# A change to a kernel

A Trainium2 kernel in raw Bass. Each change is traced through the code before it is run; then its result is given, and at the end why.

## The inputs

From the reference program:

~~~python
D_MODEL = 1024
BATCH = 1
SEQ = 1024
DEPTH = 1
DEC_BATCH = 8
DEC_SEQ = 4
PAST_LEN = 1024
PAGE_SIZE = 128
NSA_HEADS = 8
NSA_GROUPS = 2
NSA_HPG = NSA_HEADS // NSA_GROUPS
HEAD_DIM = 64
CMP_STRIDE = 16
CMP_LEN = 2 * CMP_STRIDE
CMP_HID = HEAD_DIM
SLC_BLOCK = 64
N_SEL = 16
WINDOW = 512
Q_BLOCK = 128
GLA_HEADS = 4
GLA_DK = 64
GLA_DV = 128
GLA_GATE_RANK = 16
GLA_TAU = 16.0
GLA_CHUNK = 64
D_FF = -(-8 * D_MODEL // (3 * 256)) * 256
EPS = 1e-6
NSA_Q = NSA_HEADS * HEAD_DIM
NSA_KV = 2 * NSA_GROUPS * HEAD_DIM
NSA_GATE = 3 * NSA_HEADS
GLA_QK = GLA_HEADS * GLA_DK
GLA_V = GLA_HEADS * GLA_DV
SPLIT_SIZES = (NSA_Q, NSA_KV, NSA_KV, NSA_KV, NSA_GATE, GLA_QK, GLA_QK, GLA_V, GLA_GATE_RANK, GLA_V, 2 * D_MODEL)
SPLIT_POINTS = tuple(int(s) for s in np.cumsum(SPLIT_SIZES)[:-1])
D_IN = sum(SPLIT_SIZES)
kernel_name = 'hybrid_nsa_gla_adaln_decoder_step'
~~~

The reference program's inputs, by name, type and shape:

~~~text
x_prompt: float32 [1, 1024, 1024]
x_sample: float32 [8, 4, 1024]
cache_cmp_kv: float32 [1, 80, 128, 2, 2, 64]
cache_slc_kv: float32 [1, 80, 128, 2, 2, 64]
state_win_kv: float32 [1, 8, 512, 2, 2, 64]
state_gla: float32 [1, 8, 4, 64, 128]
page_table: int32 [8, 8]
c_prompt: float32 [1, 1024]
c_sample: float32 [8, 1024]
w_ada: float32 [1, 1024, 6144]
b_ada: float32 [1, 6144]
g_pre_mix: float32 [1, 1024]
g_post_mix: float32 [1, 1024]
w_in: float32 [1, 1024, 4904]
cmp_w1_k: float32 [1, 2048, 64]
cmp_b1_k: float32 [1, 64]
cmp_w2_k: float32 [1, 64, 64]
cmp_pe_k: float32 [1, 32, 64]
cmp_w1_v: float32 [1, 2048, 64]
cmp_b1_v: float32 [1, 64]
cmp_w2_v: float32 [1, 64, 64]
cmp_pe_v: float32 [1, 32, 64]
w_gla_a2: float32 [1, 16, 256]
b_gla_a: float32 [1, 256]
gla_norm_g: float32 [1, 128]
w_nsa_o: float32 [1, 512, 1024]
w_gla_o: float32 [1, 512, 1024]
w_out: float32 [1, 1024, 1024]
g_pre_ffn: float32 [1, 1024]
g_post_ffn: float32 [1, 1024]
w_ff_gate: float32 [1, 1024, 2816]
w_ff_up: float32 [1, 1024, 2816]
w_ff_down: float32 [1, 2816, 1024]
~~~

## The kernel

This version passes the check below. Parts that the changes do not touch are left out, as marked.

~~~python
from contextlib import ExitStack
import numpy as np
import concourse.bacc as bacc
import concourse.bass as bass
from concourse import mybir
from concourse.bass_utils import run_bass_kernel_spmd
F32 = mybir.dt.float32
I32 = mybir.dt.int32
ALU = mybir.AluOpType
ACT = mybir.ActivationFunctionType
X = mybir.AxisListType.X
P = 128
D = 1024
KD = D // P
SEQ = 1024
QT = SEQ // P
NB = 8
DS = 4
ST = NB * DS
T = SEQ + ST
TT = QT + 1
# ... lines 22 to 66 left out
def allocate(nc, ctx):
# ... lines 68 to 71 left out
    def sem(name):
        return nc.alloc_semaphore(name)
    m.sb, m.sem = sb, sem
    m.ps = ctx.enter_context(nc.psum_tensor("ps", [P, 8, 512], F32))
    m.ring = sb("ring", [P, SLOTS, KD, P])
    m.hT = sb("hT", [P, KD, T])
    WORK = 4352
    sizes = [ZU * T, GH * T, TT * GH * GDV, TT * 2 * GD, WORK]
# ... lines 80 to 83 left out
    m.vg = m.big[:, at[2]:at[3]].rearrange("p (i h v) -> p i h v", i=TT, h=GH)
    m.vtm = m.big[:, at[3]:at[4]].rearrange("p (i b c) -> p i b c", i=TT, b=2)
# ... lines 86 to 119 left out
def w_block(w, col, rows=D, n=P):
    return w.rearrange("(k p) n -> p k n", p=P)[:, :rows // P, col:col + n]
# ... lines 122 to 126 left out
        ins = pe.matmul(out, w[:, k, :], rhs(k), start=first and k == 0, stop=last and k == nk - 1)
# ... lines 128 to 138 left out
        ins = pe.matmul(m.ps[0:NCOND, 7, 0:2 * P], m.cT[:, k, :], m.ring[:, 2 * pair:2 * pair + 2, k, :],
                        start=k == 0, stop=k == KD - 1)
# ... lines 141 to 143 left out
        ins = pe.transpose(m.ps[:, 7, 256 + c * NCOND:256 + (c + 1) * NCOND], m.ada_rows[:, c * P:(c + 1) * P],
                           m.ident[0:NCOND, 0:NCOND])
# ... lines 146 to 165 left out
def load_first_layer(sp, w, to, g, done):
    r = slice(64 * g, 64 * g + 64)
# ... lines 168 to 182 left out
def stage_prepare(m, I, O):
    nc, ps = m.nc, m.ps
    xs = m.zT[:, 0:9, 0:D]
    rows = m.work[:, 0:P]
# ... lines 187 to 189 left out
    ss, ms, rec, rstd = (m.work[:, 3432 + 16 * i:3432 + 16 * i + TT] for i in range(4))
# ... lines 191 to 209 left out
    groups = [(j, h) for h in range(2) for j in range(KD)]
    NP = NB // 2
    hf = m.hT[:, :, :].rearrange("p a b -> p (a b)")
# ... lines 213 to 217 left out
    with nc.Block() as block:
        @block.sync
        def _(sp):
            sp.dma_start(m.pt[:, :], I["page_table"].rearrange("b j -> (b j)").unsqueeze(0)).then_inc(pt_in, 16)
            for r0, a, n in ((V_BADA, I["b_ada"], 48), (V_GPRE, I["g_pre_mix"], 8), (V_GPOST, I["g_post_mix"], 8),
                             (V_GPRE2, I["g_pre_ffn"], 8), (V_GPOST2, I["g_post_ffn"], 8)):
                sp.dma_start(rows[r0:r0 + n, :], a.rearrange("o (a b) -> (o a) b", b=P)).then_inc(vec_in, 16)
            sp.dma_start(rows[V_GNORM:V_GNORM + 1, :], I["gla_norm_g"]).then_inc(vec_in, 16)
            for half in range(2):
                c = slice(half * HD, (half + 1) * HD)
                sp.dma_start(rows[V_B1K:V_B1K + 1, c], I["cmp_b1_k"]).then_inc(vec_in, 16)
                sp.dma_start(rows[V_B1V:V_B1V + 1, c], I["cmp_b1_v"]).then_inc(vec_in, 16)
# ... lines 230 to 251 left out
        def _(pool):
# ... lines 253 to 257 left out
            for i, w in enumerate((w1[0], m.w2[:, 0:1, :])):
# ... lines 259 to 272 left out
        def _(pe):
            pe.wait_ge(id0, 2)
            pe.wait_ge(vec_in, 16 * 14)
            pe.transpose(ps[:, 6, 0:V_N], rows[0:V_N, :], m.ident[0:V_N, 0:V_N])
# ... lines 277 to 333 left out
            for g, (j, half) in enumerate(groups):
# ... lines 335 to 348 left out
        def _(act):
            for kv, (wa, wb) in enumerate((("cmp_w1_k", "cmp_w2_k"), ("cmp_w1_v", "cmp_w2_v"))):
# ... lines 351 to 390 left out
            act.activation(rstd, rec, ACT.Sqrt).then_inc(sqrt_done, 1)
            act.wait_ge(sqrt_done, 1)
            for i in range(0, TT, 2):
# ... lines 394 to 396 left out
            for g, (j, half) in enumerate(groups):
                if g % 2 == 0:
                    act.wait_ge(xT_done, g + 1)
                    act.activation(m.hT[:, j, half * 512:(half + 1) * 512], ps[:, g % 4, :], ACT.Identity,
                                   bias=m.modT[:, SH1 + j, 0:1], scale=m.modT[:, SC1 + j, 0:1]).then_inc(ev_act, 1)
        @block.vector
        def _(dve):
# ... lines 404 to 447 left out
            dve.wait_ge(sq_done, TT)
            dve.tensor_scalar(ms, ss, 1.0 / D, EPS, ALU.mult, ALU.add).then_inc(ms_done, 1)
            dve.wait_ge(ms_done, 2)
            dve.reciprocal(rec, ms).then_inc(ms_done, 1)
            write(1, NP - 1)
            dve.wait_ge(sqrt_done, 1)
            for i in range(1, TT, 2):
# ... lines 455 to 457 left out
            for g, (j, half) in enumerate(groups):
                if g % 2 == 1:
                    dve.wait_ge(xT_done, g + 1)
                    dve.tensor_scalar(m.hT[:, j, half * 512:(half + 1) * 512], ps[:, g % 4, :],
# ... lines 462 to 464 left out
            hs = m.hT[:, :, SEQ:T].rearrange("p j (b s) -> p j b s", s=DS)
# ... lines 466 to 477 left out
def stage_project(m, I, O):
    nc, ps = m.nc, m.ps
# ... lines 480 to 493 left out
    def stores(i):
        n = P if i < QT else ST
        def rows(name, half):
# ... lines 497 to 502 left out
        out = [(rows("cmp", 0), kst[0:n, i % 2, 0]), (rows("cmp", 1), kst[0:n, i % 2, 3]),
               (rows("slc", 0), kst[0:n, i % 2, 1]), (rows("slc", 1), m.vtm[0:n, i, 0, :])]
        if i >= QT - WIN // P:
            out += [(rows("win", 0), kst[0:n, i % 2, 2]), (rows("win", 1), m.vtm[0:n, i, 1, :])]
        return out
    stored = [16 * sum(len(stores(j)) for j in range(i % 2, i + 1, 2)) for i in range(TT)]
    with nc.Block() as block:
        @block.sync
        def _(sp):
# ... lines 512 to 520 left out
            for i in range(TT):
# ... lines 522 to 525 left out
            for i in (TT - 2, TT - 1):
                sp.wait_ge(rows_out[i % 2], stored[i])
# ... lines 528 to 536 left out
        def _(pe):
            def unit(it, s):
                for n in range(NN):
                    pe.wait_ge(bank_free[3 * s + n], it + 1)
                    ins = product(pe, ps[:, 3 * s + n, 0:NW], m.ring[:, s],
                                  lambda k: m.hT[:, k, n * NW:(n + 1) * NW])
# ... lines 543 to 554 left out
            for n in range(NN):
                pe.wait_ge(bank_free[n], ZU // 2 + 1)
                ins = product(pe, ps[0:56, n, 0:NW], narrow, lambda k: m.hT[:, k, n * NW:(n + 1) * NW])
# ... lines 558 to 561 left out
            for i in range(TT):
                n = P if i < QT else ST
                tok = slice(i * P, i * P + n)
# ... lines 565 to 568 left out
                for c, t in enumerate((Z_KC, Z_KS, Z_KW, Z_VC)):
                    ins = pe.transpose(ps[0:n, b, c * P:(c + 1) * P], m.zT[:, t, tok], m.ident[:, :])
                ins.then_inc(tposed, 1)
                for c, t in enumerate((Z_VS, Z_VW)):
# ... lines 573 to 585 left out
        def _(act):
# ... lines 587 to 596 left out
            for i in range(TT):
                n = P if i < QT else ST
                act.wait_ge(tposed, 3 * i + 1)
                if i >= 2:
                    act.wait_ge(rows_out[i % 2], stored[i - 2])
# ... lines 602 to 604 left out
        def _(dve):
# ... lines 606 to 618 left out
            for i in range(TT):
# ... lines 620 to 632 left out
    ins = pool.affine_select(out=ap, in_=ap, compare_op=ALU.is_ge, fill=0.0, base=base, pattern=pattern,
                             channel_multiplier=mult)
    return ins
def stage_gla(m, I, O):
    nc, ps = m.nc, m.ps
# ... lines 638 to 659 left out
    ss, ms, rec, rstd = (W[:, 64 * i:64 * i + TT * GH] for i in range(4))
# ... lines 661 to 666 left out
    d_ready, e_ready, m_done, own = (m.sem("decay_exponents"), m.sem("decay_factors"), m.sem("operands_decayed"),
# ... lines 668 to 675 left out
    scaled = m.sem("gla_scaled")
    w1_zero, w1_in = m.sem("first_layer_zeroed"), m.sem("first_layer_in")
    w1k = first_layer_in_ring(m)
    with nc.Block() as block:
# ... lines 680 to 741 left out
        def _(pe):
            pe.wait_ge(a2_in, 32)
            for i in range(TT):
# ... lines 745 to 757 left out
            for p in range(2):
# ... lines 759 to 772 left out
                def scores(i):
                    for hh in range(2):
                        r = slice(64 * hh, 64 * hh + 64)
                        tok = slice(i * P, (i + 1) * P)
# ... lines 777 to 779 left out
                def sums(i):
                    for hh in range(2):
                        r = slice(64 * hh, 64 * hh + 64)
# ... lines 783 to 802 left out
                for hh in range(2):
                    r = slice(64 * hh, 64 * hh + 64)
# ... lines 805 to 813 left out
                for hh in range(2):
                    r = slice(64 * hh, 64 * hh + 64)
# ... lines 816 to 826 left out
            for i in range(TT):
                n = P if i < QT else ST
                pe.wait_ge(scaled, i + 1)
# ... lines 830 to 835 left out
        def _(act):
# ... lines 837 to 847 left out
            for p in range(2):
# ... lines 849 to 864 left out
                for c in range(2):
                    for g in range(2):
                        r = slice(64 * c, 64 * c + 64)
# ... lines 868 to 871 left out
            for i in range(TT):
# ... lines 873 to 877 left out
            act.wait_ge(nrm, TT + 2)
            act.activation(rstd, rec, ACT.Sqrt).then_inc(sq, 1)
            act.wait_ge(sq, TT + 1)
            for i in range(TT):
# ... lines 882 to 886 left out
        def _(dve):
            steps = [0]
            def chain(ins):
                steps[0] += 1
                ins.then_inc(own, 1)
                dve.wait_ge(own, steps[0])
# ... lines 893 to 907 left out
            for p in range(2):
# ... lines 909 to 942 left out
                for j in range(2 * QT):
                    dve.wait_ge(kv_mm, 2 * QT * p + j + 1)
                    for hh in range(2):
                        r = slice(64 * hh, 64 * hh + 64)
# ... lines 947 to 987 left out
            for i in range(TT):
# ... lines 989 to 992 left out
            dve.wait_ge(nrm, TT)
            dve.tensor_scalar(ms, ss, 1.0 / GDV, EPS, ALU.mult, ALU.add).then_inc(nrm, 1)
            dve.wait_ge(nrm, TT + 1)
            dve.reciprocal(rec, ms).then_inc(nrm, 1)
            dve.wait_ge(sq, TT + 1)
            for i in range(TT):
                n = P if i < QT else ST
                dve.tensor_tensor(m.vg[0:n, i], m.vg[0:n, i],
                                  rstd[0:n, i * GH:(i + 1) * GH].unsqueeze(2).to_broadcast([n, GH, GDV]),
                                  ALU.mult).then_inc(scaled, 1)
def stage_compress(m, I, O):
    nc, ps = m.nc, m.ps
# ... lines 1005 to 1058 left out
def stage_samples(m, I, O):
    nc, ps = m.nc, m.ps
    W, tail = m.work, m.tail
    RB = 2 * HP * DS
# ... lines 1063 to 1082 left out
    on, gt = W[:, 2400:2528], W[:, 2528:2592]
# ... lines 1084 to 1092 left out
    k_mm, s_mm, s_ok, ex, r_ok, i_mm = (m.sem("key_tiles_scored"), m.sem("scores_summed"), m.sem("scores_masked"),
# ... lines 1094 to 1109 left out
    with nc.Block() as block:
# ... lines 1111 to 1150 left out
        def _(pe):
# ... lines 1152 to 1179 left out
            for r, (q, br) in enumerate(seq):
                rows = lambda b: slice(RB * b, RB * b + RB)
                qcols = lambda b: Qf[:, (BQ * q + b) * RB:(BQ * q + b + 1) * RB]
                if br == 0:
                    for b in range(BQ):
                        ins = pe.matmul(ps[rows(b), 0, 0:63], qcols(b), m.ckT[:, 1 + BQ * q + b, 0:63], start=True, stop=True)
                    ins.then_inc(s_mm, 1)
                else:
                    turn_keys(q, br, 0)
                    for b in range(BQ):
# ... lines 1190 to 1195 left out
                        for c in range(KJ[br] // 4):
                            ins = pe.matmul(ps[rows(b), c, :], qcols(b), KT[n % 2][:, 512 * c:512 * (c + 1)], start=True,
# ... lines 1198 to 1204 left out
                if br == 0:
                    pe.wait_ge(r_ok, q + 1)
# ... lines 1207 to 1221 left out
                for b in range(BQ):
                    out = ps[rows(b), 2, 0:GD]
                    if br == 0:
                        ins = pe.matmul(out, PT[0:63, 0, rows(b)], m.cvt[0:63, 1 + BQ * q + b, :], start=True, stop=True)
                    else:
                        for j in range(KJ[br]):
                            pe.matmul(out, PT[:, j, rows(b)], kv[b][:, j, GD:2 * GD] if br == 1 else vw[:, b, j, :], start=j == 0, stop=False)
                        ins = pe.matmul(out, PT[0:ST, 8, rows(b)], m.vtm[0:ST, QT, br - 1, :], start=False, stop=True)
# ... lines 1230 to 1236 left out
        def _(act):
# ... lines 1238 to 1245 left out
            for r, (q, br) in enumerate(seq):
# ... lines 1247 to 1270 left out
        def _(dve):
            steps = [0]
            def chain(ins):
                steps[0] += 1
                ins.then_inc(c_own, 1)
                dve.wait_ge(c_own, steps[0])
            dve.wait_ge(c_pool, 11)
            for g in range(2):
                for h in range(HP):
                    r = slice(64 * g, 64 * g + 64)
# ... lines 1281 to 1299 left out
            for r, (q, br) in enumerate(seq):
# ... lines 1301 to 1323 left out
                chain(dve.reciprocal(rden, den))
                if br == 0:
                    dve.tensor_scalar(Pn[:, 0:63], S[:, 0:63], rden, None, ALU.mult).then_inc(r_ok, 1)
# ... lines 1327 to 1345 left out
                toks = slice(BQ * DS * q, BQ * DS * (q + 1))
                for g in range(2):
                    gr = slice(64 * g, 64 * g + 64)
# ... lines 1349 to 1361 left out
def stage_attention(m, I, O):
    nc, ps = m.nc, m.ps
# ... lines 1364 to 1389 left out
    o_ok, own, oT = m.sem("item_output_added"), m.sem("attention_vector_chain"), m.sem("attention_turned")
# ... lines 1391 to 1395 left out
    before = lambda w: w - 2 if w >= 2 else -1
    with nc.Block() as block:
# ... lines 1398 to 1401 left out
        def _(pool):
# ... lines 1403 to 1420 left out
            with pool.Fori(0, HP) as it:
                item(pool, qk, it, -1)
                for g in range(2):
                    r = slice(64 * g, 64 * g + 64)
# ... lines 1425 to 1541 left out
        def _(dve):
# ... lines 1543 to 1547 left out
            def chain(it, ins):
                step[0] += 1
                ins.then_inc(own, 1)
                dve.wait_ge(own, it * per + step[0])
# ... lines 1552 to 1573 left out
            def output(it, w):
                br, qt, g = items[w]
                if w == W0:
# ... lines 1577 to 1580 left out
                    chain(it, dve.reciprocal(fac16, den16))
# ... lines 1582 to 1590 left out
                else:
                    piece(dve, pv, it, p0[w] + npc[w] - 1)
                    item(dve, o_ok, it, w - 1)
                    chain(it, dve.reciprocal(rden, den[w % 4]))
# ... lines 1595 to 1615 left out
def stage_merge(m, I, O):
    nc, ps = m.nc, m.ps
# ... lines 1618 to 1622 left out
    r_sig, r_mul, r_ok = m.sem("r_sigmoid"), m.sem("r_silu"), m.sem("gla_gated")
# ... lines 1624 to 1637 left out
    with nc.Block() as block:
# ... lines 1639 to 1655 left out
        def _(pe):
            for u in range(GH):
                pe.wait_ge(m.w_in[u], 16 * (l0[u] + 1))
                for n in range(NN):
# ... lines 1660 to 1662 left out
                    ins = product(pe, ps[:, b, 0:NW], m.ring[:, u], lambda k: m.hT[:, k, n * NW:(n + 1) * NW])
# ... lines 1664 to 1668 left out
            pe.wait_ge(r_ok, 4 * NN)
            l1 = [l0[s] + (s < GH) for s in range(SLOTS)]
            with pe.Fori(0, KD // 2) as it:
                for jj in range(2):
# ... lines 1673 to 1675 left out
                    for n in range(NN):
                        t = 3 * jj + n
                        b = 4 * (t % 2)
                        tok = slice(n * NW, (n + 1) * NW)
                        pe.wait_ge(bank, it * 6 + (t + 1))
                        last = [product(pe, ps[:, b + c, 0:NW], m.ring[:, 3 * jj + c], lambda k: m.hT[:, k, tok])
# ... lines 1682 to 1701 left out
        def _(act):
            for u in range(GH):
                for n in range(NN):
                    b = 3 * (u % 2) + n
                    r_ready(act, u, n)
                    if u >= 2:
                        act.wait_ge(r_ok, 3 * (u - 2) + n + 1)
# ... lines 1709 to 1734 left out
        def _(pool):
            for u in range(GH):
                for n in range(NN):
# ... lines 1738 to 1740 left out
                    pool.tensor_tensor(og, og, rt[b], ALU.mult).then_inc(r_ok, 1)
# ... lines 1742 to 1752 left out
def stage_mix(m, I, O):
    nc, ps = m.nc, m.ps
    u0, l0 = m.used, m.loads
    R = m.rest
    rst, ones = R[:, 0:T], R[:, T:T + P]
# ... lines 1758 to 1761 left out
    xr = m.hT[:, :, :].rearrange("p k t -> p (k t)")[:, 0:QT * D].rearrange("p (i d) -> p i d", d=D)
    xs = m.vg[0:ST].rearrange("p i h v -> p (i h v)")[:, 0:D]
    x_in, summed, bank = m.sem("x_rows_in"), m.sem("mix_tile_summed"), [m.sem(f"mix_bank_free{b}") for b in range(6)]
    sq_ok, acc_ok, ss_mm, r_ok = m.sem("mix_squares"), m.sem("squares_added"), m.sem("mean_squares"), m.sem("rstd_steps")
    xT, x2_ok, sq2_ok = m.sem("x_turned"), m.sem("residual_ready"), m.sem("residual_squares")
    own, pre = m.sem("mix_vector_chain"), m.sem("mix_constants")
    n_ok = [m.sem("h_even_tiles_scaled"), m.sem("h_odd_tiles_scaled")]
    scaled, rt_ok, ss2_mm = m.sem("odd_tiles_scaled"), m.sem("roots_ready"), m.sem("residual_squares_summed")
    halves = [slice(0, 512), slice(512, T)]
    LAG = 5
    EARLY_ROOT = 12
    groups = [(h, k) for h in range(2) for k in range(KD)]
    G = len(groups)
    with nc.Block() as block:
        @block.sync
        def _(sp):
# ... lines 1778 to 1783 left out
            for hh in range(2):
                for c, w in enumerate(("w_ff_gate", "w_ff_up")):
                    sp.dma_start(m.ring[:, 2 + 2 * hh + c], w_block(I[w][0], hh * P)).then_inc(m.w_in[2 + 2 * hh + c], 16)
        @block.gpsimd
        def _(pool):
            pool.memset(ones, 1.0 / D).then_inc(pre, 1)
# ... lines 1790 to 1799 left out
            for g, (h, k) in enumerate(groups):
                if k % 2:
                    pool.wait_ge(rt_ok, h + 1)
                    v = m.x2T[:, k, 512 * h:512 * (h + 1)]
                    pool.tensor_tensor(v, v, rst[:, 512 * h:512 * (h + 1)], ALU.mult).then_inc(scaled, 1)
            for g, (h, k) in enumerate(groups):
                if k % 2:
                    pool.wait_ge(rt_ok, h + 3)
                    pool.wait_ge(x2_ok, g + 1)
                    pool.tensor_tensor(m.hT[:, k, 512 * h:512 * (h + 1)], m.x2T[:, k, 512 * h:512 * (h + 1)],
                                       rst[:, 512 * h:512 * (h + 1)], ALU.mult).then_inc(n_ok[1], 1)
        @block.tensor
        def _(pe):
# ... lines 1813 to 1821 left out
            pe.wait_ge(pre, 1)
# ... lines 1823 to 1830 left out
            pe.wait_ge(r_ok, 1)
            for i in range(G + LAG):
                if i < G:
                    h, k = groups[i]
# ... lines 1835 to 1844 left out
                if i >= LAG:
                    h, k = groups[i - LAG]
# ... lines 1847 to 1854 left out
        def _(act):
# ... lines 1856 to 1864 left out
            def root(n):
                r = rst[:, halves[n % 2]]
                act.wait_ge(r_ok, n + 2)
                act.activation(r, r, ACT.Sqrt).then_inc(rt_ok, 1)
            root(0)
            root(1)
            for g, (h, k) in enumerate(groups):
# ... lines 1872 to 1879 left out
            for g, (h, k) in enumerate(groups):
                if g == KD:
                    root(3)
                v = m.hT[:, k, 512 * h:512 * (h + 1)]
# ... lines 1884 to 1886 left out
        def _(dve):
            steps = [0]
            def chain(ins):
                steps[0] += 1
                ins.then_inc(own, 1)
                dve.wait_ge(own, steps[0])
# ... lines 1893 to 1901 left out
            for b in range(3):
                ins = dve.tensor_scalar(rst[:, b * NW:(b + 1) * NW], ps[:, b, 0:NW], EPS, None, ALU.add)
            ins.then_inc(r_ok, 1)
            dve.wait_ge(r_ok, 1)
            for r in halves:
                dve.reciprocal(rst[:, r], rst[:, r]).then_inc(r_ok, 1)
            def inverse(h):
                dve.wait_ge(ss2_mm, (KD, G + 1)[h])
                ins = dve.tensor_scalar(rst[:, 512 * h:512 * (h + 1)], ps[:, h, :], EPS, None, ALU.add)
                if h:
                    ins = dve.tensor_scalar(rst[:, SEQ:T], ps[:, 2, 0:ST], EPS, None, ALU.add)
                chain(ins)
                dve.reciprocal(rst[:, halves[h]], rst[:, halves[h]]).then_inc(r_ok, 1)
            v = m.x2T[:, :, SEQ:T]
            vb = v.rearrange("p k (b s) -> p k b s", s=DS)
            for g, (h, k) in enumerate(groups):
                t = m.x2T[:, k, 512 * h:512 * (h + 1)]
                dve.wait_ge(rt_ok, h + 1)
                if k % 2 == 0:
                    chain(dve.tensor_tensor(t, t, rst[:, 512 * h:512 * (h + 1)], ALU.mult))
                else:
                    dve.wait_ge(scaled, g // 2 + 1)
# ... lines 1924 to 1928 left out
            chain(dve.tensor_tensor(v, v, rst[:, SEQ:T].unsqueeze(1).to_broadcast([P, KD, ST]), ALU.mult))
# ... lines 1930 to 1932 left out
            def normalise(h):
                dve.wait_ge(rt_ok, h + 3)
                for k in range(0, KD, 2):
                    dve.tensor_tensor(m.hT[:, k, 512 * h:512 * (h + 1)], m.x2T[:, k, 512 * h:512 * (h + 1)],
                                      rst[:, 512 * h:512 * (h + 1)], ALU.mult).then_inc(n_ok[0], 1)
# ... lines 1938 to 1940 left out
            hs = m.hT[:, :, SEQ:T]
            hb = hs.rearrange("p k (b s) -> p k b s", s=DS)
            chain(dve.tensor_tensor(hs, v, rst[:, SEQ:T].unsqueeze(1).to_broadcast([P, KD, ST]), ALU.mult))
            chain(dve.tensor_tensor(hb, hb, per_batch(m, SC2), ALU.mult))
            dve.tensor_tensor(hb, hb, per_batch(m, SH2), ALU.add)
    m.used += KD
    m.loads = [l0[s] + (KD // 2 if s < 2 else 0) for s in range(SLOTS)]
def stage_ffn_up(m, I, O):
    nc, ps = m.nc, m.ps
    u0, l0 = m.used, m.loads
    R = m.rest
    sg = [R[:, NW * b:NW * (b + 1)] for b in range(6)]
    step_mm, sig, mid = m.sem("hidden_summed"), m.sem("hidden_sigmoid"), m.sem("hidden_silu")
    bank = m.sem("hidden_banks_free")
    IT = KF // 2
    with nc.Block() as block:
        @block.sync
        def _(sp):
            with sp.Fori(1, IT) as it:
                for hh in range(2):
                    for c, w in enumerate(("w_ff_gate", "w_ff_up")):
                        slot = 2 + 2 * hh + c
                        sp.wait_ge(m.w_used, it * 4 + (u0 + 2 * hh + c - 3))
                        sp.dma_start(m.ring[:, slot], dyn_block(I[w][0], it * 2 + hh)).then_inc(m.w_in[slot], 16)
            for u in range(2):
                for c in range(3):
                    slot = 3 * u + c
                    if slot >= 2:
                        sp.wait_ge(m.w_used, u0 + 2 * KF - 4 + slot - 2 + 1)
                    load_down(sp, m, I, u, c, slot)
        @block.tensor
        def _(pe):
            with pe.Fori(0, IT) as it:
                for hh in range(2):
                    for c in range(2):
                        pe.wait_ge(m.w_in[2 + 2 * hh + c], it * 16 + 16 * (l0[2 + 2 * hh + c] + 1))
                    for n in range(NN):
                        t = 3 * hh + n
                        pe.wait_ge(bank, it * 6 + (t + 1))
                        last = [product(pe, ps[:, 2 * n + c, 0:NW], m.ring[:, 2 + 2 * hh + c],
                                        lambda k: m.hT[:, k, n * NW:(n + 1) * NW]) for c in range(2)]
                        if n < NN - 1:
                            last[1].then_inc(step_mm, 1)
                        else:
                            for x in last:
                                x.then_inc(m.w_used, 1)
        @block.scalar
        def _(act):
            with act.Fori(0, IT) as it:
                for hh in range(2):
                    for n in range(NN):
                        if n < NN - 1:
                            act.wait_ge(step_mm, it * 4 + (2 * hh + n + 1))
                        else:
                            act.wait_ge(m.w_used, it * 4 + (u0 + 2 * hh + 2))
                        act.activation(sg[3 * hh + n], ps[:, 2 * n, 0:NW], ACT.Sigmoid).then_inc(sig, 1)
        @block.vector
        def _(dve):
            dve.sem_inc(bank, 3)
            with dve.Fori(0, IT) as it:
                for hh in range(2):
                    for n in range(NN):
                        t = 3 * hh + n
                        dve.wait_ge(sig, it * 6 + (t + 1))
                        dve.tensor_tensor(sg[t], sg[t], ps[:, 2 * n, 0:NW], ALU.mult).then_inc(mid, 1)
                        dve.wait_ge(mid, it * 6 + (t + 1))
                        dve.tensor_tensor(m.guT[:, bass.ds(it * 2 + hh, 1), n * NW:(n + 1) * NW],
                                          sg[t].unsqueeze(1), ps[:, 2 * n + 1:2 * n + 2, 0:NW], ALU.mult).then_inc(bank, 1)
    m.used += 2 * KF
    m.loads = [l0[s] + (IT if s >= 2 else 0) for s in range(SLOTS)]
DOWN = [(0, 8), (8, 16), (16, KF)]
def load_down(sp, m, I, u, c, slot):
    a, b = DOWN[c]
    v = I["w_ff_down"][0].rearrange("(k p) n -> p k n", p=P)[:, a:b, bass.ds(u * P, P)]
    sp.dma_start(m.ring[:, slot, 0:b - a, :], v).then_inc(m.w_in[slot], 16)
def stage_ffn_down(m, I, O):
    nc, ps = m.nc, m.ps
    u0, l0 = m.used, m.loads
    R = m.rest
    rst, ones = R[:, 0:T], R[:, T:T + P]
    sq = [R[:, T + P + NW * b:T + P + NW * (b + 1)] for b in range(4)]
    rows = [m.guT[:, 0:2, :].rearrange("p u t -> p (u t)")[:, D * i:D * (i + 1)] for i in range(2)]
# ... lines 2023 to 2032 stand in the diff
            with sp.Fori(1, KD // 2) as it:
                for u in range(2):
                    for c in range(3):
# ... lines 2036 to 2042 stand in the diff
                    sp.dma_start(O["y_s"].rearrange("b s d -> (b s) d"), rows[i % 4][0:ST, :]).then_inc(stored[i % 4], 16)
            for i in range(4):
                sp.wait_ge(stored[i], 16 * len(range(i, TT, 4)))
        @block.gpsimd
        def _(pool):
            pool.memset(ones, 1.0 / D).then_inc(pre, 1)
            pool.memset(m.acc[:, :], 0.0).then_inc(acc_ok, 1)
            pool.wait_ge(acc_ok, 1)
            pool.sem_inc(acc_ok, 1)
            with pool.Fori(0, KD // 2) as it:
                for t in range(6):
                    n = t % 3
                    a = m.acc[:, n * NW:(n + 1) * NW]
# ... lines 2056 to 2061 stand in the diff
                for s in range(2):
                    for c, (a, b) in enumerate(DOWN):
                        pe.wait_ge(m.w_in[3 * s + c], it * 16 + 16 * (l0[3 * s + c] + 1))
                        for n in range(NN):
                            if c == 0:
                                pe.wait_ge(bank[3 * s + n], it + 1)
                            ins = product(pe, ps[:, 3 * s + n, 0:NW], m.ring[:, 3 * s + c, 0:b - a],
                                          lambda k: m.guT[:, a + k, n * NW:(n + 1) * NW], first=c == 0, last=c == 2)
                            if c == 2 and n < NN - 1:
                                ins.then_inc(summed, 1)
                        ins.then_inc(m.w_used, 1)
            pe.wait_ge(pre, 1)
            pe.wait_ge(acc_ok, 2 + 3 * KD)
            for b in range(3):
                pe.wait_ge(bank[b], KD // 2 + 1)
                ins = pe.matmul(ps[:, b, 0:NW], ones, m.acc[:, b * NW:(b + 1) * NW], start=True, stop=True)
# ... lines 2078 to 2089 stand in the diff
                ins.then_inc(yT, 1)
        @block.scalar
        def _(act):
            with act.Fori(0, KD // 2) as it:
                for t in range(6):
                    s, n = t // 3, t % 3
                    if n < NN - 1:
                        act.wait_ge(summed, it * 4 + (2 * s + n + 1))
                    else:
# ... lines 2099 to 2114 stand in the diff
            def chain(ins):
                steps[0] += 1
                ins.then_inc(own, 1)
                dve.wait_ge(own, steps[0])
            for b in range(6):
                dve.sem_inc(bank[b], 1)
            with dve.Fori(0, KD // 2) as it:
                for t in range(6):
                    s, n = t // 3, t % 3
                    dve.wait_ge(sq_ok, it * 6 + (t + 1))
                    dve.tensor_copy(m.hT[:, bass.ds(it * 2 + s, 1), n * NW:(n + 1) * NW], ps[:, t:t + 1, 0:NW]).then_inc(
                        bank[t], 1)
# ... lines 2127 to 2143 stand in the diff
            fb = f.rearrange("p k (b s) -> p k b s", s=DS)
# ... lines 2145 to 2150 stand in the diff
        ("win_p", (1, 1, WIN, 2, 2, HD)), ("win_s", (1, NB, WIN, 2, 2, HD)),
        ("gla_p", (1, 1, GH, GDK, GDV)), ("gla_s", (1, NB, GH, GDK, GDV))]
STAGES = [stage_prepare, stage_project, stage_gla, stage_compress, stage_samples, stage_attention, stage_merge,
          stage_mix, stage_ffn_up, stage_ffn_down]
def build(nc, I, O, probe=None, upto=len(STAGES)):
    with ExitStack() as ctx:
        m = allocate(nc, ctx)
        m.n_pool = I["cache_cmp_kv"].shape[1]
        for stage in STAGES[:upto]:
            with nc.cleanup_on_exit():
                stage(m, I, O)
        if probe is not None:
            probe(m)
def kernel(**inputs):
    nc = bacc.Bacc("TRN2", target_bir_lowering=False, num_devices=1)
    arrays, I, O = {}, {}, {}
    for name, a in inputs.items():
        a = np.ascontiguousarray(a)
        arrays["in_" + name] = a
        I[name] = nc.dram_tensor("in_" + name, a.shape, mybir.dt.from_np(a.dtype), kind="ExternalInput").ap()
    for name, shape in OUTS:
        O[name] = nc.dram_tensor("out_" + name, shape, F32, kind="ExternalOutput").ap()
    build(nc, I, O)
    r = run_bass_kernel_spmd(nc, [arrays], core_ids=[0])
    return tuple(r.results[0]["out_" + name] for name, _ in OUTS)
~~~

## The check

Each version is built for the chip and then run in the instruction-level simulator with its race detector on. The run must end, and the outputs must be finite and agree with the reference within bounds. A version can fail by a data race, a semaphore race, a deadlock, NaN or inf, wrong values, a read of memory that it has not written, or a refusal by the build. The simulator fills memory that was never written with NaN and refuses most reads of bytes that still belong to an earlier tile.

## Change 1, to the kernel above

~~~diff
--- before.py
+++ after.py
@@ -2023,10 +2023,19 @@
     rows += [m.guT[:, 2:4, :].rearrange("p u t -> p (u t)")[:, D * i:D * (i + 1)] for i in range(2)]
     summed, bank = m.sem("f_tile_summed"), [m.sem(f"f_bank_free{b}") for b in range(6)]
     sq_ok, acc_ok, ss_mm, r_ok = m.sem("f_squares"), m.sem("f_squares_added"), m.sem("f_mean_squares"), m.sem("f_rstd_steps")
-    own, pre, y_ok, yT, y_row = m.sem("f_vector_chain"), m.sem("f_constants"), m.sem("y_ready"), m.sem("y_turned"), m.sem("y_rows")
+    own, pre, y_ok, yT = m.sem("f_vector_chain"), m.sem("f_constants"), m.sem("y_ready"), m.sem("y_turned")
+    y_row = [m.sem("y_left_rows_by_act"), m.sem("y_right_rows_by_act"), m.sem("y_right_rows_by_dve")]
+    rt_ok, scaled = m.sem("f_roots_ready"), m.sem("odd_f_tiles_scaled")
+    halves = [slice(0, 512), slice(512, T)]
     stored = [m.sem(f"y_stored{i}") for i in range(4)]
     groups = [(h, k) for h in range(2) for k in range(KD)]
     G = len(groups)
+    def rows_ready(e, i):
+        e.wait_ge(y_row[0], i + 1)
+        if i < QT // 2:
+            e.wait_ge(y_row[1], i + 1)
+        else:
+            e.wait_ge(y_row[2], i - QT // 2 + 1)
     with nc.Block() as block:
         @block.sync
         def _(sp):
@@ -2036,7 +2045,7 @@
                         sp.wait_ge(m.w_used, it * 6 + (u0 + 3 * u + c - 5))
                         load_down(sp, m, I, it * 2 + u, c, 3 * u + c)
             for i in range(TT):
-                sp.wait_ge(y_row, 2 * i + 2)
+                rows_ready(sp, i)
                 if i < QT:
                     sp.dma_start(O["y_p"][0, i * P:(i + 1) * P, :], rows[i % 4]).then_inc(stored[i % 4], 16)
                 else:
@@ -2056,6 +2065,11 @@
                     pool.wait_ge(sq_ok, it * 6 + (t + 1))
                     pool.wait_ge(acc_ok, it * 6 + (t + 2))
                     pool.tensor_tensor(a, a, sq[t % 4], ALU.add).then_inc(acc_ok, 1)
+            for g, (h, k) in enumerate(groups):
+                if k % 2:
+                    pool.wait_ge(rt_ok, h + 1)
+                    f = m.hT[:, k, 512 * h:512 * (h + 1)]
+                    pool.tensor_tensor(f, f, rst[:, 512 * h:512 * (h + 1)], ALU.mult).then_inc(scaled, 1)
         @block.tensor
         def _(pe):
             with pe.Fori(0, KD // 2) as it:
@@ -2078,12 +2092,12 @@
             ins.then_inc(ss_mm, 1)
             for b in range(3, 6):
                 pe.wait_ge(bank[b], KD // 2 + 1)
-            pe.wait_ge(r_ok, 3)
+            pe.wait_ge(r_ok, 1)
             for i in range(TT):
                 n = P if i < QT else ST
                 pe.wait_ge(y_ok, G // 2 * (i // 4 + 1) if i < QT else G + 1)
                 if i >= 4:
-                    pe.wait_ge(y_row, 2 * (i - 3))
+                    rows_ready(pe, i - 4)
                 for k in range(KD):
                     ins = pe.transpose(ps[0:n, 2 * (i % 4) + k // 4, (k % 4) * P:(k % 4 + 1) * P],
                                        m.x2T[:, k, i * P:i * P + n], m.ident[:, :])
@@ -2099,16 +2113,17 @@
                         act.wait_ge(m.w_used, it * 6 + (u0 + 3 * s + 3))
                     act.wait_ge(acc_ok, it * 6 + (t + 1))
                     act.activation(sq[t % 4], ps[:, t, 0:NW], ACT.Square).then_inc(sq_ok, 1)
-            act.wait_ge(r_ok, 2)
-            act.activation(rst, rst, ACT.Sqrt).then_inc(r_ok, 1)
+            for h, r in enumerate(halves):
+                act.wait_ge(r_ok, h + 2)
+                act.activation(rst[:, r], rst[:, r], ACT.Sqrt).then_inc(rt_ok, 1)
             for i in range(TT):
                 n = P if i < QT else ST
                 act.wait_ge(yT, i + 1)
                 if i >= 4:
                     act.wait_ge(stored[i % 4], 16 * (i // 4))
-                for c in range(2):
+                for c in range(2 if i < QT // 2 else 1):
                     act.activation(rows[i % 4][0:n, 512 * c:512 * (c + 1)], ps[0:n, 2 * (i % 4) + c, :], ACT.Copy).then_inc(
-                        y_row, 1)
+                        y_row[c], 1)
         @block.vector
         def _(dve):
             steps = [0]
@@ -2127,17 +2142,17 @@
             dve.wait_ge(ss_mm, 1)
             for b in range(3):
                 ins = dve.tensor_scalar(rst[:, b * NW:(b + 1) * NW], ps[:, b, 0:NW], EPS, None, ALU.add)
-                if b < 2:
-                    ins.then_inc(own, 1)
-                    steps[0] += 1
             ins.then_inc(r_ok, 1)
-            dve.wait_ge(own, steps[0])
             dve.wait_ge(r_ok, 1)
-            dve.reciprocal(rst, rst).then_inc(r_ok, 1)
-            dve.wait_ge(r_ok, 3)
+            for r in halves:
+                dve.reciprocal(rst[:, r], rst[:, r]).then_inc(r_ok, 1)
             for g, (h, k) in enumerate(groups):
                 f, v = m.hT[:, k, 512 * h:512 * (h + 1)], m.x2T[:, k, 512 * h:512 * (h + 1)]
-                chain(dve.tensor_tensor(f, f, rst[:, 512 * h:512 * (h + 1)], ALU.mult))
+                dve.wait_ge(rt_ok, h + 1)
+                if k % 2 == 0:
+                    chain(dve.tensor_tensor(f, f, rst[:, 512 * h:512 * (h + 1)], ALU.mult))
+                else:
+                    dve.wait_ge(scaled, g // 2 + 1)
                 dve.scalar_tensor_tensor(out=v, in0=f, scalar=m.modT[:, GA2 + k, 0:1], in1=v, op0=ALU.mult,
                                          op1=ALU.add).then_inc(y_ok, 1)
             f, v = m.hT[:, :, SEQ:T], m.x2T[:, :, SEQ:T]
@@ -2145,6 +2160,11 @@
             chain(dve.tensor_tensor(f, f, rst[:, SEQ:T].unsqueeze(1).to_broadcast([P, KD, ST]), ALU.mult))
             chain(dve.tensor_tensor(fb, fb, per_batch(m, GA2), ALU.mult))
             dve.tensor_tensor(v, v, f, ALU.add).then_inc(y_ok, 1)
+            for i in range(QT // 2, TT):
+                n = P if i < QT else ST
+                dve.wait_ge(yT, i + 1)
+                dve.wait_ge(stored[i % 4], 16 * (i // 4))
+                dve.tensor_copy(rows[i % 4][0:n, 512:1024], ps[0:n, 2 * (i % 4) + 1, :]).then_inc(y_row[2], 1)
 OUTS = [("y_p", (1, SEQ, D)), ("y_s", (NB, DS, D)),
         ("cmp_p", (1, 1, SEQ, 2, 2, HD)), ("cmp_s", (1, NB, DS, 2, 2, HD)),
         ("slc_p", (1, 1, SEQ, 2, 2, HD)), ("slc_s", (1, NB, DS, 2, 2, HD)),
~~~

### Trace

1. The hunks in order.
- Semaphores: `y_row` becomes a list of three; `rt_ok` and `scaled` are new; `halves` is 0:512 and 512:1056; the helper `rows_ready(e, i)` is new.
- SP: the wait before a row store becomes `rows_ready(sp, i)`.
- Pool: eight multiplies of odd `m.hT[:, k]` slices by `rst`, counted on `scaled`.
- PE: `r_ok` wait drops from 3 to 1; the bank-reuse wait becomes `rows_ready(pe, i - 4)`.
- ACT: the single Sqrt splits in two on `rt_ok`; right-half copies happen only for i < 4.
- DVE: two `own` increments and their wait go; the reciprocal splits; odd k waits on `scaled`; five right-half copies from PSUM are added at the end.

2. Constants: QT = 8, TT = 9, KD = 8, T = 1056, NW = 352 (three column blocks cover T), G = 16. Tile i uses banks 2*(i%4) and 2*(i%4)+1, and `rows[i % 4]`.

3. Is the first `rst` chain still ordered? DVE issues three `tensor_scalar` ops into 0:352, 352:704 and 704:1056; only the third increments `r_ok`, to 1. The reciprocal of 0:512 reads blocks 0 and 1, whose own increments are removed. The Trainium skill's PSUM page calls the VectorE queue strict FIFO, and its VectorE page says a same-engine read can be stale unless a semaphore or one intervening DVE op stands between. Here `dve.wait_ge(r_ok, 1)` waits for the completion of the third op, which follows the other two in that FIFO, and for blocks 0 and 1 at least one DVE op intervenes. The printed stage_mix uses the same three-op, one-increment sequence followed by half reciprocals. Covered.

4. `r_ok` values: 1 after the adds, 2 after reciprocal 0:512, 3 after reciprocal 512:1056. All come from DVE in order. The ACT loop waits `h + 2`: 2 for h = 0, 3 for h = 1. Sqrt of 0:512 may run beside the reciprocal of 512:1056; the columns are disjoint. The old third increment came from ACT; that Sqrt now counts on `rt_ok`, so `r_ok` has a single incrementer and 3 cannot be met by the wrong one.

5. Does PE lose anything with `r_ok` at 1? The wait protects banks 0 to 2, which the DVE adds read. At 1 those three reads are over. Banks 3 to 5 keep `pe.wait_ge(bank[b], KD // 2 + 1)`. The first transpose also waits `y_ok` 8, and DVE reaches that long after the reciprocals. The data read is `m.x2T`, not `rst`, so nothing else hung on 3.

6. Pool and DVE sharing of hT. Pool visits g = 1, 3, 5, 7 at `rt_ok` 1, then 9, 11, 13, 15 at `rt_ok` 2; `scaled` goes 1 to 8. DVE at odd g waits `g // 2 + 1`: g = 1 gives 1, g = 7 gives 4, g = 9 gives 5, g = 15 gives 8. Each matches the Pool op on the same (h, k). DVE multiplies only even k, so no slice is scaled twice and none is skipped. In group (0, 1) DVE then reads f after Pool's completed write.

7. Does Pool read hT after it is written? The writers are the DVE `tensor_copy` ops into `m.hT[:, bass.ds(it * 2 + s, 1), ...]`. For k = 7 these are t = 3 to 5 on the last trip, and `ss_mm` does not cover them, since PE's wait before the ones matmul names only banks 0 to 2. The path is DVE copy, later DVE adds and reciprocal on the same FIFO, `r_ok` 2, ACT Sqrt, `rt_ok` 1, Pool. Completion on that FIFO precedes the increment of `r_ok`. The path holds without the bank waits.

8. Pool operands: f and `rst` are SBUF fp32 with 512 columns over the same partitions, so Pool never touches PSUM. Columns stop at 1024; DVE alone handles 1024:1056 of f after having waited `rt_ok` 2 in the group loop, and the second Sqrt half includes those columns. Nothing writes `rst` after the Sqrts, so Pool and DVE reading it together is harmless. The shared port only blocks one of the two for a time.

9. Removed `own` counts: `steps[0]` used to be 2 before the loop, with two matching increments. Both the increments and the additions to `steps` are gone. In the new loop g = 0 takes 1, g = 2 takes 2, g = 14 takes 8, and the two tail chains take 9 and 10. The counts agree.

10. `y_ok`: one increment per group on DVE, 8 after h = 0, 16 after h = 1, 17 after the tail. PE waits 8 for i = 0 to 3, 16 for i = 4 to 7, 17 for i = 8. The columns match.

11. Row counters. ACT gives `y_row[0]` once per i, nine in all, and `y_row[1]` for i = 0 to 3, four in all. DVE gives `y_row[2]` for i = 4 to 8, five in all. SP: i = 0 waits 1 and 1; i = 3 waits 4 and 4; i = 4 waits `y_row[0]` 5 and `y_row[2]` 1; i = 8 waits 9 and 5. PE: i = 4 waits 1 and 1 (tile 0); i = 7 waits 4 and 4; i = 8 calls `rows_ready(pe, 4)`, 5 and 1. Each counter has one incrementing engine, so the old two-per-tile sum is properly divided.

12. PSUM collision between the new DVE read and another engine? At i = 4 ACT reads bank 0 and DVE bank 1, different banks. DVE waits `yT` 5, the last transpose of tile 4, so PE is done with bank 1 until tile 8, and that needs `y_row[2]` 1. At i = 5 DVE reads bank 3 while PE may write tile 6 in banks 4 and 5. At i = 8 the readers take banks 0 and 1 after `yT` 9. For n = 32 the eight transposes fill all 512 columns of each bank on partitions 0:32, so no unwritten column is read.

13. Row buffer reuse: DVE writes `rows[0][:, 512:1024]` at i = 4 after `stored[0]` 16, which is the full completion of store 0; at i = 8 it waits 32. ACT has the same waits for the left half. Store 4 cannot be issued before both writers passed 16, so two stores never share `stored[0]` in flight. The guT bytes under `rows` were read by PE products before the transposes, and `yT` orders them.

14. Can the waits close a cycle? DVE starts copies only after `y_ok` 17, which needs ACT's roots and Pool's scaling alone. ACT at i = 4 waits `yT` 5 and store 0; PE tile 4 waits ACT's tile 0 and `y_ok` 16; store 0 waits ACT's tile 0. DVE at i = 4 needs no later tile. PE tile 8 waits DVE copy 4, which needs only `yT` 5 and store 0. At i = 8, `stored[0]` 32 waits store 4, fed by ACT and DVE copies 4. Everything advances.

15. Build: four semaphores net, about two dozen in this stage; what earlier stages keep is not printed, but the growth is small. The DVE copy is PSUM to SBUF in fp32, one PSUM input. No tile is added.

16. No fault remains. The riskiest new access is Pool's read of the last odd hT slices, closed by `pool.wait_ge(rt_ok, h + 1)` through ACT's wait on DVE's `r_ok`; next is DVE's bank read, closed by `dve.wait_ge(yT, i + 1)` and PE's `rows_ready(pe, i - 4)`. A pass is expected.

Verdict before the run: it passes the check (chance of passing: 93 in 100).

### Result

The version passed the check.

## Why change 1 passed

A near version failed with a semaphore race:

~~~text
SemaphoreRace: DVE (I-9961) increments semaphore 127:y_right_rows from 4 to 5 and is not ordered after SP (I-9365)'s wait for it >= 2, which can be met by Activation (I-9788) (incremented it to 2) and also by this update: on hardware the wait may pass after either.
~~~

From that version to this one:

~~~diff
--- before.py
+++ after.py
@@ -2025,5 +2025,5 @@
     sq_ok, acc_ok, ss_mm, r_ok = m.sem("f_squares"), m.sem("f_squares_added"), m.sem("f_mean_squares"), m.sem("f_rstd_steps")
     own, pre, y_ok, yT = m.sem("f_vector_chain"), m.sem("f_constants"), m.sem("y_ready"), m.sem("y_turned")
-    y_row = [m.sem("y_left_rows"), m.sem("y_right_rows")]
+    y_row = [m.sem("y_left_rows_by_act"), m.sem("y_right_rows_by_act"), m.sem("y_right_rows_by_dve")]
     rt_ok, scaled = m.sem("f_roots_ready"), m.sem("odd_f_tiles_scaled")
     halves = [slice(0, 512), slice(512, T)]
@@ -2031,4 +2031,10 @@
     groups = [(h, k) for h in range(2) for k in range(KD)]
     G = len(groups)
+    def rows_ready(e, i):
+        e.wait_ge(y_row[0], i + 1)
+        if i < QT // 2:
+            e.wait_ge(y_row[1], i + 1)
+        else:
+            e.wait_ge(y_row[2], i - QT // 2 + 1)
     with nc.Block() as block:
         @block.sync
@@ -2040,6 +2046,5 @@
                         load_down(sp, m, I, it * 2 + u, c, 3 * u + c)
             for i in range(TT):
-                for c in range(2):
-                    sp.wait_ge(y_row[c], i + 1)
+                rows_ready(sp, i)
                 if i < QT:
                     sp.dma_start(O["y_p"][0, i * P:(i + 1) * P, :], rows[i % 4]).then_inc(stored[i % 4], 16)
@@ -2093,6 +2098,5 @@
                 pe.wait_ge(y_ok, G // 2 * (i // 4 + 1) if i < QT else G + 1)
                 if i >= 4:
-                    for c in range(2):
-                        pe.wait_ge(y_row[c], i - 3)
+                    rows_ready(pe, i - 4)
                 for k in range(KD):
                     ins = pe.transpose(ps[0:n, 2 * (i % 4) + k // 4, (k % 4) * P:(k % 4 + 1) * P],
@@ -2161,5 +2165,5 @@
                 dve.wait_ge(yT, i + 1)
                 dve.wait_ge(stored[i % 4], 16 * (i // 4))
-                dve.tensor_copy(rows[i % 4][0:n, 512:1024], ps[0:n, 2 * (i % 4) + 1, :]).then_inc(y_row[1], 1)
+                dve.tensor_copy(rows[i % 4][0:n, 512:1024], ps[0:n, 2 * (i % 4) + 1, :]).then_inc(y_row[2], 1)
 OUTS = [("y_p", (1, SEQ, D)), ("y_s", (NB, DS, D)),
         ("cmp_p", (1, 1, SEQ, 2, 2, HD)), ("cmp_s", (1, NB, DS, 2, 2, HD)),
~~~

The weak point is who counts the right halves. ACT copies them for i = 0 to 3, DVE for i = 4 to 8.

In the near version both engines incremented one semaphore, `y_right_rows`. SP's wait for tile 1 is >= 2, normally met by ACT's copy of tile 1. DVE's copy of tile 4 waits only for `yT` 5 and `stored[0]` 16. These lead back to PE's reuse of tile 0's banks and to store 0, which SP issues before its tile-1 wait. Nothing places that increment after the wait, and the message reports this: DVE's update from 4 to 5 is not ordered after SP's wait >= 2.

The values 4 and 5 belong to the simulated schedule. In another order DVE could supply the second count while ACT's right half of tile 1 is unfinished, and SP would store an incomplete row (not run).

The rule, from the message: a wait must not be one that a different, unordered increment can also meet. Here `y_row[c]` in ACT and `y_row[2]` in DVE give each counter one engine. `rows_ready` selects `y_row[1]` below `QT // 2` and `y_row[2]` with i - 3 from there on, so counts follow that engine's order. The pass settles the simulated run, not the chip.

The trace in hindsight. The forecast was right. Step 11 decided it: it recounted nine, four and five increments and saw that "Each counter has one incrementing engine", which is exactly what the near version lacked. It did not show how an early DVE increment could meet a tile-1 wait, though step 14 had the needed fact, that DVE's copy of tile 4 needs only `yT` 5 and store 0. Step 16 ranked Pool's hT read as riskiest and left the two right-half counters unmentioned. The pass settles, for the checker, the removed `own` increments of step 3, the Pool ordering of step 7 and the wait cycle of step 14. Step 15 left the earlier stages' semaphores uncounted, since their lines are not printed; the build accepted the total.

To carry over. When part of a loop's copies moves to a second engine, check whether both still increment one semaphore, and whether the new engine's first increment is ordered, for every earlier wait on it, after that wait or after the increments that it counted; if not, give each engine its own counter and recompute each wait's value.
